# A change to a kernel

A Trainium2 kernel in raw Bass. Each change is traced through the code before it is run; then its result is given, and at the end why.

## The inputs

From the reference program:

~~~python
D_MODEL = 1024
BATCH = 1
SEQ = 256
DEPTH = 1
RET_HEADS = 8
RET_DK = 64
RET_DV = 128
RET_CHUNK = 128
ROPE_BASE = 10000.0
SB_HEADS = 8
SB_DH = 64
SB_BLOCK = 128
PEER_HEADS = 8
N_KEYS = 128
N_EXPERTS = N_KEYS * N_KEYS
PEER_TOPK = 16
PEER_DKEY = 256
PEER_CHUNK = 128
EPS = 1e-6
RET_QK = RET_HEADS * RET_DK
RET_V = RET_HEADS * RET_DV
SB_W = SB_HEADS * SB_DH
IN_SIZES = (RET_QK, RET_QK, RET_V, RET_V, SB_W, SB_W, SB_W, D_MODEL, D_MODEL)
IN_WIDTH = sum(IN_SIZES)
DEPTH_2 = 2
CHUNK = 64
N_MIXERS = 2
N_A_LAYERS = (DEPTH_2 + 1) // 2
N_B_LAYERS = DEPTH_2 // 2
SGU_CHUNK = 2 * CHUNK
SGU_HALF = D_MODEL
SGU_GROUPS = 16
SGU_GROUP_DIM = SGU_HALF // SGU_GROUPS
RWKV_HEAD_DIM = 64
RWKV_HEADS = D_MODEL // RWKV_HEAD_DIM
DECAY_LORA = 64
AAA_LORA = 64
GATE_LORA = 160
GN_EPS = 64e-5
N_SHIFT_MIX = 6
FFN_DIM = 2816
CONV_WIDTH = 3
RMS_EPS = 1e-6
_drawn_inputs = setup_inputs
def setup_inputs(seed=0):
    out = dict(first_inputs(seed))
    for name, value in second_inputs(seed + 1).items():
        if name != "x":
            out[name + "_2"] = value
    return out
def setup_inputs(seed=0):
    import zlib
    import numpy as np
    out = dict(_drawn_inputs(seed))
    spreads = {}
    factors = {'ret_k_norm': 2.995,
     'ret_group_norm': 2.78,
     'sb_q_norm': 3.978,
     'sb_k_norm': 4.257,
     'sgu_b_in_2': 3.666,
     'sgu_g_v_2': 5.213,
     'rwkv_w1_2': 8.0,
     'rwkv_w2_2': 8.0,
     'rwkv_a0_2': 3.331,
     'rwkv_a1_2': 8.0,
     'rwkv_a2_2': 8.0,
     'rwkv_k_k_2': 3.266,
     'rwkv_ln_w_2': 3.01,
     'rwkv_ln_b_2': 7.784,
     'ffn_conv_b_2': 3.216}
    for name, (base, spread) in spreads.items():
        noise = np.random.default_rng([zlib.crc32(name.encode()), seed]).standard_normal(out[name].shape)
        drawn = base * np.exp(spread * noise) if base else spread * noise
        out[name] = __import__('jax').numpy.asarray(drawn.astype(out[name].dtype))
    for name, factor in factors.items():
        out[name] = (out[name] * factor).astype(out[name].dtype)
    return out
~~~

## The kernel

This version passes the check below. Parts that the changes do not touch are left out, as marked.

~~~python
import numpy as np
import concourse.bass as bass
from concourse import mybir
P = 128
D = 1024
KT = D // P
SEQ = 256
TC = SEQ // P
HEADS = 8
DK = 64
DV = 128
N_KEYS = 128
# ... lines 13 to 16 left out
RCH = 64
NRC = SEQ // RCH
PAIRS = 8
# ... lines 20 to 30 left out
RQ, RK, RV, SQ, SK, SV, RG, GA, GB = 0, 512, 1024, 2048, 2560, 3072, 3584, 4608, 5632
# ... lines 32 to 34 left out
CONST_AT = {}
_at = 0
for _n, _w in CONST_PARTS:
    CONST_AT[_n] = (_at, _w)
# ... lines 39 to 44 left out
PARAM_AT = {}
# ... lines 46 to 50 left out
UNIT_W = 2048
RAW_SLOTS = 5
HI_SLOTS = 3
UNIT_PARTS = [("WIN", 26), ("BRET", 4), ("BSB", 2), ("WOUT", 4), ("WQ", 8), ("SV", 4), ("SU", 4), ("WS", 1), ("SOUT", 4),
              ("R", 4), ("K", 4), ("LORA1", 1), ("LORA2", 1), ("V", 4), ("GATE1", 1), ("GATE2", 1), ("WO", 4)]
UNIT_AT = {}
_at = 0
for _n, _w in UNIT_PARTS:
    UNIT_AT[_n] = _at
    _at += _w
N_UNITS = _at
WHOLE_UNITS = [UNIT_AT[_n] for _n in ("WS", "LORA1", "LORA2", "GATE1", "GATE2")]
SPLIT_UNITS = [n for n in range(N_UNITS) if n not in WHOLE_UNITS]
SLOT_OF = [n % RAW_SLOTS if n < UNIT_AT["R"] else (n - UNIT_AT["R"]) % RAW_SLOTS for n in range(N_UNITS)]
BEFORE = [max([m for m in range(n) if SLOT_OF[m] == SLOT_OF[n]], default=None) for n in range(N_UNITS)]
N_WIN = 13
ROWS_RING = 8
# ... lines 68 to 79 stand in the diff
    def __init__(self, eng, sem):
        self.eng, self.sem, self.n = eng, sem, 0
    def mark(self, ins):
        ins.then_inc(self.sem, 1)
        self.n += 1
    def sync(self):
        self.eng.wait_ge(self.sem, self.n)
# ... lines 87 to 89 left out
def build(nc, d_x, d_const, d_param, d_rows, d_ring, d_k12, d_u, d_v, d_up, d_down, d_brow, d_final, d_out, upto=99):
    plan = BankPlan()
    sems = {}
    def S(name):
        if name not in sems:
            sems[name] = nc.alloc_semaphore(name)
        return sems[name]
    base = (nc.sbuf_base + 31) // 32 * 32
    total = (nc.sbuf_base + nc.sbuf_bytes_remaining - base) // 4
    def view(name, at, shape, dt=F32):
        return nc.alloc_sbuf_tensor_at(name, [P] + list(shape), dt, offset=base + 4 * at)
    at = 0
# ... lines 102 to 115 left out
    XN_AT = at - TC * D
    XT = keep("XT", [KT, SEQ])
    XT_AT = at - KT * SEQ
    QK_GAIN_AT = at
    qk_gain = keep("qk_gain", [4, DK])
    stat = keep("stat", [512])
    EXTRA_AT = at
    at += 1536
    RING_AT = at
    SLOT_W = 2 * UNIT_W
    raw_at = [RING_AT + UNIT_W * n for n in range(RAW_SLOTS)]
    unit_raw = [view(f"unit_raw{n}", w, [UNIT_W]) for n, w in enumerate(raw_at)]
    unit_lo = [view(f"unit_lo{n}", w, [UNIT_W], F32R) for n, w in enumerate(raw_at)]
    HI_AT = RING_AT + RAW_SLOTS * UNIT_W
    unit_hi = [view(f"unit_hi{n}", HI_AT + UNIT_W * n, [UNIT_W], F32R) for n in range(HI_SLOTS)]
    ARENA_AT = RING_AT + (RAW_SLOTS + HI_SLOTS) * UNIT_W
# ... lines 132 to 135 left out
    def C(name):
        a, w = CONST_AT[name]
        return const[:, a:a + w]
# ... lines 139 to 142 left out
    ident = C("ident")
    decay = C("decay").rearrange("p (h i) -> p h i", h=HEADS)
    cos, sin = (C(n).rearrange("p (c f) -> p c f", c=TC) for n in ("cos", "sin"))
# ... lines 146 to 164 left out
    Y = proj[:, :, RQ:RQ + 1024]
# ... lines 166 to 205 left out
    MASKS_AT = CONST_AT["up_to"][0]
# ... lines 207 to 244 left out
    g_final = b_v
    def unit(name, n, shape=(KT, SEQ), dt=F32):
        return view(name, ARENA_AT + 2048 * n, list(shape), dt)
    XX = unit("XX", 0)
    MX = [unit("MX0", 1), unit("MX1", 2)]
    mx_lo = [unit("mx_lo0", 1, dt=F32R), unit("mx_lo1", 2, dt=F32R)]
    mx_hi = [unit("mx_hi0", 7, dt=F32R), unit("mx_hi1", 9, dt=F32R)]
    rT, kT, sgT, aaT, gT = (unit(n, 3 + i) for i, n in enumerate(("rT", "kT", "sgT", "aaT", "gT")))
    vst = unit("vst", 8, (NRC, PAIRS, DK))
    bonusT = unit("bonusT", 0)
    vtok = XN
    kkT, ssT, kfT, rateT = unit("kkT", 9), unit("ssT", 8), kT, bonusT
    clT = view("clT", DECAY_AT, [KT, SEQ])
    starts = view("starts", BROW_AT, [KT * SEQ])
    decT = clT
# ... lines 260 to 292 stand in the diff
    raw_loaded = [S(f"raw{i}_loaded") for i in range(RAW_SLOTS)]
    release = {}
    hi_made = {}
    def wait_loaded(eng, n):
        eng.wait_ge(raw_loaded[SLOT_OF[n]], 16 * (SLOT_OF[:n].count(SLOT_OF[n]) + 1))
# ... lines 298 to 308 stand in the diff
    def wait_x(eng, i, cs=range(TC)):
        for c in cs:
            if i == 0:
                eng.wait_ge(S(f"x{c}_loaded"), 16)
            elif i % 2:
                for j in range(2):
                    wait_drained(eng, ({1: "wo", 3: "so", 5: "wo2"}[i], j, c))
            else:
                eng.wait_ge(S("experts_added" if i == 2 else "ffn_added"), {2: 0, 4: 0, 6: 4}[i] + 2 * c + 2)
    def bc(ap, shape):
        return ap.to_broadcast([P] + list(shape))
    with nc.Block() as block:
# ... lines 321 to 336 stand in the diff
                return hi, lo, lambda: pe.wait_ge(S("unit_hi_ready"), h + 1), lambda: pe.wait_ge(S("unit_lo_ready"), h + 1)
            def whole_unit(n):
                wait_loaded(pe, n)
                return unit_raw[SLOT_OF[n]]
# ... lines 341 to 351 left out
            def rows(name, n, j, x_hi_, x_lo_, halves=2, arrived=None):
                outs = [fill((name, j, c)) for c in range(TC)]
                for half in range(halves):
                    hi, lo, wait_hi, wait_lo = parts(n + half, 4)
                    at_ = lambda x, k, c: x[:, 4 * half + k, c * P:(c + 1) * P]
# ... lines 357 to 395 left out
            def heads_turned(s):
                pe.wait_ge(S("qk_ready"), s + 1)
                for g in range(2):
                    o = fill(("qk", s, g))
                    for j in range(4):
                        m, c = 2 * g + j // 2, j % 2
                        at_ = (RQ, RK, SQ, SK)[s] + m * P
# ... lines 403 to 432 left out
            def stick_values(half):
# ... lines 434 to 436 left out
                for h in range(4):
                    r = slice(DK * (h % 2), DK * (h % 2) + DK)
                    at_ = (h // 2) * SEQ
# ... lines 440 to 684 left out
            for x, (name, after) in enumerate((("w2", "lw"), ("a2", "la"))):
                wait_drained(pe, (after,))
                for b in range(4):
                    o = fill((name, b))
                    for m in range(2):
                        at_ = 1024 * x + (2 * b + m) * P
# ... lines 691 to 693 left out
            pe.wait_ge(S("masks_loaded"), 16)
# ... lines 695 to 711 left out
            wait_drained(pe, ("lg",))
            for b in range(4):
                o = fill(("g2", b))
                for m in range(2):
                    at_ = (2 * b + m) * P
                    mm(o[:, m * SEQ:(m + 1) * SEQ], g2[:, at_:at_ + P], lora[:, 2, :], start=True, stop=False)
# ... lines 718 to 848 stand in the diff
                for c in range(NRC):
                    t = nc.tensor.transpose(o[0:DK, c * P:(c + 1) * P], ys[:, c, p, :], ident)
                full(("yt", p), t)
            def yg_arrived(k):
# ... lines 853 to 860 left out
        def _(sp):
            def load(n, free=False):
                if BEFORE[n] is not None and not free:
                    wait_released(sp, BEFORE[n])
                sp.dma_start(unit_raw[SLOT_OF[n]][:, :], d_ring[n]).then_inc(raw_loaded[SLOT_OF[n]], 16)
# ... lines 866 to 874 left out
            last = {1: UNIT_AT["BRET"], 2: UNIT_AT["WQ"]}.get(upto, UNIT_AT["SV"])
# ... lines 876 to 979 left out
        def _(act):
# ... lines 981 to 1019 left out
            def copy(name, dst):
                o = wait_filled(act, name)
                drain(name, A(dst, o[:, :], ACT.Copy))
# ... lines 1023 to 1165 left out
            def feed_forward(l):
                base_ = FBLOCKS * l
                at_ = PARAM_AT[f"conv{l}"]
# ... lines 1169 to 1260 left out
            A(ssT[:, :, :], ssT[:, :, :], ACT.Sqrt).then_inc(S("kk_sd"), 1)
# ... lines 1262 to 1265 left out
            A(sgT[:, :, :], sgT[:, :, :], ACT.Exp, scale=DECAY_SCALE).then_inc(S("exp_ready"), 1)
# ... lines 1267 to 1273 left out
            t.then_inc(S("bonus_scaled"), 1)
            o = wait_filled(act, ("lg",))
            A(lora[:, 2, :], o[:, 0:SEQ], ACT.Sigmoid)
            act.wait_ge(S("lora_zeroed"), 1)
# ... lines 1278 to 1296 stand in the diff
            copy(("y_", NRC - 1), ys[:, NRC - 1, :, :])
            act.wait_ge(S("ys_ms"), 2)
            A(stat[:, last_scale:160], stat[:, last_scale:160], ACT.Sqrt).then_inc(S("ys_sd"), 1)
            units_ahead(UNIT_AT["WO"] + 1)
# ... lines 1301 to 1310 left out
        def _(ve):
# ... lines 1312 to 1314 left out
            def norm_rows(i):
                wait_x(ve, i)
                ve.wait_ge(S("norm_ss"), 2 * i + 2)
                V.tensor_scalar(stat[:, 16 + 2 * i:18 + 2 * i], stat[:, 2 * i:2 * i + 2], 1.0 / D, EPS, ALU.mult, ALU.add).then_inc(S("norm_ms"), 1)
# ... lines 1319 to 1332 left out
            def lo_of(name, dst, hi, gain=None):
                o = wait_filled(ve, name)
                ve.wait_ge(S("turned_hi"), hi_made[name])
                for m in range(2):
                    src = o[:, m * SEQ:(m + 1) * SEQ]
# ... lines 1338 to 1343 left out
            def norm_split(i, gain, x_lo_):
                for b in range(4):
                    two = slice(2 * b, 2 * b + 2)
                    lo_of(("xt", i, b), x_lo_[:, two, :], x_hi[:, two, :], (gain, 2 * b))
            def copy(name, dst):
                o = wait_filled(ve, name)
                drain(name, V.tensor_copy(dst, o[:, :]))
# ... lines 1351 to 1361 left out
            def heads_view(s):
                at_ = (RQ, RK, SQ, SK)[s]
                return proj[:, :, at_:at_ + 512].rearrange("p c (h d) -> p c h d", h=HEADS)
            def head_norm(s):
# ... lines 1366 to 1384 left out
                x1, x2 = x[:, :, :, 0:half], x[:, :, :, half:DK]
# ... lines 1386 to 1424 left out
                V.tensor_copy(stat[:, 480:481], C("ones")[:, 0:1]).then_inc(S("stick_log_ready"), 1)
# ... lines 1426 to 1547 left out
            step.mark(V.tensor_copy(iota_bank[:, 0:N_KEYS], C("iota")))
            step(V.tensor_copy(ones_bank[:, :], bc(C("ones")[:, 0:1], [512])))
# ... lines 1550 to 1636 left out
            def feed_forward(l):
                base_ = FBLOCKS * l
                at_ = PARAM_AT[f"conv{l}"]
# ... lines 1640 to 1704 left out
            V.tensor_tensor_scan(flat(clT), starts[:, :], flat(sgT), 0.0, ALU.mult, ALU.add).then_inc(S("cl_ready"), 1)
            ve.wait_ge(S("cl_ready"), 1)
            V.tensor_tensor(sgT[:, :, :], clT[:, :, :], sgT[:, :, :], ALU.subtract).then_inc(S("cl_before_ready"), 1)
            for b in range(4):
                o = wait_filled(ve, ("kn", b))
                drain(("kn", b), V.tensor_scalar(ssT[:, 2 * b:2 * b + 2, :], o[:, :].rearrange("p (m t) -> p m t", m=2), 1e-24, None, ALU.max))
            ve.wait_ge(S("rate_ready"), 1)
            V.tensor_tensor(kfT[:, :, :], kT[:, :, :], rateT[:, :, :], ALU.mult).then_inc(S("kf_ready"), 1)
            ve.wait_ge(S("kk_sd"), 1)
            step(V.reciprocal(ssT[:, :, :], ssT[:, :, :]))
            V.tensor_tensor(kkT[:, :, :], kkT[:, :, :], ssT[:, :, :], ALU.mult).then_inc(S("kk_ready"), 1)
# ... lines 1716 to 1719 left out
            step.mark(V.scalar_tensor_tensor(kkT[:, :, :], kkT[:, :, :], -1.0, sgT[:, :, :], ALU.mult, ALU.mult))
            step.mark(V.tensor_copy(dec_end, decT[:, :, :].rearrange("p m (c t) -> p m c t", t=RCH)[:, :, :, RCH - 1]))
            ve.wait_ge(S("bonus_ready"), 1)
            step.mark(V.tensor_tensor(rT[:, :, :], rT[:, :, :], decT[:, :, :], ALU.mult))
# ... lines 1724 to 1746 stand in the diff
                step(V.tensor_reduce(each(64, c), ys[:, c, :, :], AX, ALU.add))
                V.tensor_scalar(each(64, c), each(64, c), 1.0 / DK, None, ALU.mult).then_inc(S("rows_mean_ready"), 1)
# ... lines 1749 to 1805 stand in the diff
            ve.wait_ge(S("ln_loaded"), 32)
            scale = stat[:, 96:128].rearrange("p (c m) -> p c m", c=NRC)
            def rows_variance(cs):
                w = slice(PAIRS * cs.start, PAIRS * cs.stop)
                V.tensor_scalar(stat[:, 128:160][:, w], stat[:, 96:128][:, w], 1.0 / DK, GN_EPS, ALU.mult, ALU.add).then_inc(S("ys_ms"), 1)
            def rows_scaled(cs, turn):
# ... lines 1812 to 1814 left out
                ve.wait_ge(S("rows_shift_ready"), cs.stop)
                for h in range(2):
                    m = slice(h * PAIRS // 2, (h + 1) * PAIRS // 2)
                    step(V.tensor_tensor(ys[:, cs, m, :], ys[:, cs, m, :], bc(scale[:, cs, m].unsqueeze(3), [cs.stop - cs.start, PAIRS // 2, DK]), ALU.mult))
                    V.tensor_tensor(ys[:, cs, m, :], ys[:, cs, m, :], vst[:, cs, m, :], ALU.add).then_inc(S("ys_ready"), 1)
            step.sync()
            early, late = slice(0, NRC - 1), slice(NRC - 1, NRC)
# ... lines 1822 to 1825 left out
            ve.wait_ge(S("rows_mean_ready"), NRC)
# ... lines 1827 to 1837 left out
            for p in range(PAIRS):
                o = wait_filled(ve, ("yt", p))
                src = o[0:DK, :].rearrange("v (c q t) -> v c q t", c=NRC, q=2)
# ... lines 1841 to 1855 left out
        def _(g):
# ... lines 1857 to 1901 left out
                    lo_up(i * 2 + 2, 0)
                    lo_down(i * 2 + 1, 1)
                lo_down(FBLOCKS - 1, 0)
            feed_forward(0)
# ... lines 1906 to 1911 stand in the diff
            units_lo(UNIT_AT["WO"])
            g.wait_ge(S("kf_ready"), 1)
# ... lines 1914 to 1930 stand in the diff
                y = ys[:, c, :, :]
                g.wait_ge(S("rows_mean_ready"), c + 1)
                mean = stat[:, 64 + PAIRS * c:64 + PAIRS * (c + 1)]
                step(TT(y, y, bc(mean.unsqueeze(2), [PAIRS, DK]), ALU.subtract))
                TT(ysq[:, c, :, :], y, y, ALU.mult).then_inc(S("rows_squared"), 1)
                g.wait_ge(S("rows_squared"), c + 1)
                step(TT(y, y, ln_w[:, :, :], ALU.mult))
            def rows_shift(c):
                wait_filled(g, ("y_", c))
                wait_drained(g, ("bo", c))
# ... lines 1941 to 1970 stand in the diff
def _constants():
    out = np.zeros((P, CONST_W), np.float32)
    def put(name, a):
        at, w = CONST_AT[name]
# ... lines 1975 to 1999 left out
def _layout(inputs):
    f = {k: np.asarray(v) for k, v in inputs.items()}
    z = np.float32
    def tiles(w, width=512):
# ... lines 2004 to 2006 left out
    rq, rk, rv, rg, sq, sk, sv, ga, gb = np.split(w_in, np.cumsum([512, 512, 1024, 1024, 512, 512, 512, 1024])[:8], axis=1)
# ... lines 2008 to 2011 left out
    for unit, n, at in ((lora1, "rwkv_w1_2", 0), (lora1, "rwkv_a1_2", 512), (gate1, "rwkv_g1_2", 0)):
# ... lines 2013 to 2064 left out
~~~

## The check

Each version is built for the chip and then run in the instruction-level simulator with its race detector on. The run must end, and the outputs must be finite and agree with the reference within bounds. A version can fail by a data race, a semaphore race, a deadlock, NaN or inf, wrong values, a read of memory that it has not written, or a refusal by the build. The simulator fills memory that was never written with NaN and refuses most reads of bytes that still belong to an earlier tile. The race detector takes semaphore waits and drains, with what follows from them, as order. Queue order serves between TensorE's matmuls and transposes, except in the row-tile case below; on another engine it does not order a compute instruction's write after an earlier compute instruction's read, whatever the distance. It also counts as data races, when nothing orders them, two engines on one PSUM bank and 32-partition quadrant, reads included; two matmuls from different row tiles of one tiling mode into one bank and quadrant; and two Pool instructions in which different Q7 cores both read or both write the same 16 partitions, the cores being counted from each operand's start partition. A wait on an engine's compute instruction covers its earlier compute instructions. Most reads of SBUF or PSUM bytes last written under another tensor's name are refused, padding included.

## Change 1, to the kernel above

~~~diff
--- before.py
+++ after.py
@@ -68,12 +68,14 @@
 class BankPlan:
     def __init__(self):
         self.uses = [0] * 8
+        self.fills = [0] * 8
         self.at = {}
         self.next = 0
-    def take(self, name):
+    def take(self, name, fills=1):
         b = self.next
         self.next = (b + 1) % 8
-        self.at[name] = (b, self.uses[b])
+        self.fills[b] += fills
+        self.at[name] = (b, self.uses[b], self.fills[b])
         self.uses[b] += 1
         return self.at[name]
 class Steps:
@@ -260,33 +262,41 @@
     incT = view("incT", XT_AT, [KT, SEQ])
     one_less_ka = stat[:, 360:360 + KT]
     lora = view("lora", EXTRA_AT, [4, SEQ])
-    spare_at = [raw_at[SLOT_OF[UNIT_AT["WO"] + i // 2]] + 1024 * (i % 2) for i in range(8)]
-    def twice(name, at_, i):
-        return [view(f"{name}{n}", w, [PAIRS, P]) for n, w in enumerate((at_, spare_at[i]))]
-    bd_a, bd_r = twice("bd_a", ARENA_AT + 2048 * 1, 0), twice("bd_r", ARENA_AT + 2048 * 1 + 1024, 1)
-    bd_b, bd_k, bd_n = (view(n, ARENA_AT + w, [PAIRS, P]) for n, w in (("bd_b", 2048 * 2), ("bd_k", 2048 * 2 + 1024), ("bd_n", 2048 * 5)))
-    BD = [bd_a[0], bd_r[0], bd_b, bd_k, bd_n, bd_a[1], bd_r[1]]
-    kslot = [HI_AT + 1024 * i for i in range(6)] + [raw_at[(SLOT_OF[UNIT_AT["WO"]] + 4) % RAW_SLOTS] + 1024 * i for i in range(2)]
-    m_xd, m_yd, m_ex, m_x2, m_y2, m_x4, m_y4 = (
-        view(n, kslot[i], [PAIRS, P]) for i, n in enumerate(("m_xd", "m_yd", "m_ex", "m_x2", "m_y2", "m_x4", "m_y4")))
-    m_r = twice("m_r", kslot[7], 2)
-    ak, rb = twice("ak", XT_AT, 3), twice("rb", XT_AT + 1024, 4)
-    rk_, btok = twice("rk_", XN_AT, 5), twice("btok", XN_AT + 1024, 6)
-    ktok = twice("ktok", ARENA_AT + 2048 * 5 + 1024, 7)
-    st8 = view("st8", EXTRA_AT, [PAIRS, DK])
-    rhs8 = view("rhs8", EXTRA_AT + 512, [PAIRS, DK])
-    u8 = view("u8", EXTRA_AT + 1024, [PAIRS, DK])
+    by_head = lambda name, at_, n=1: view(name, at_, [PAIRS, DK] if n == 1 else [PAIRS, n, DK])
+    chunk_at = [RING_AT + 3584 * c for c in range(NRC)]
+    rb_x = [by_head(f"rb_x{c}", w, 2) for c, w in enumerate(chunk_at)]
+    rk_ak = [by_head(f"rk_ak{c}", w + 1024, 2) for c, w in enumerate(chunk_at)]
+    m_inv, btok, ktok = ([by_head(f"{n}{c}", w + 2048 + 512 * i) for c, w in enumerate(chunk_at)] for i, n in enumerate(("m_inv", "btok", "ktok")))
+    SPARE_AT = RING_AT + 3584 * NRC
+    assert SPARE_AT + 1024 + 512 <= ARENA_AT
+    lane_at = [[ARENA_AT + 2048 + 512 * i for i in range(6)], [XN_AT + 512 * i for i in range(6)],
+               [ARENA_AT + 2048 * 5 + 512 * i for i in range(4)] + [SPARE_AT, SPARE_AT + 512]]
+    m_ex, m_y, m_x2, m_y2, m_x4, m_y4 = ([by_head(f"{n}{e}", w[i]) for e, w in enumerate(lane_at)] for i, n in enumerate(("m_ex", "m_y", "m_x2", "m_y2", "m_x4", "m_y4")))
+    st = [by_head("st0", EXTRA_AT), by_head("st1", SPARE_AT + 1024)]
+    rhs8 = by_head("rhs8", EXTRA_AT + 512)
+    u8 = by_head("u8", EXTRA_AT + 1024)
+    COMPACT_AT = CONST_AT["cos"][0]
+    iu_su, iu_su16 = (view(n, COMPACT_AT + P * i, [2, DK]) for i, n in enumerate(("iu_su", "iu_su16")))
+    eu_c, sl16_c = (view(n, COMPACT_AT + 2 * P + DK * i, [DK]) for i, n in enumerate(("eu_c", "sl16_c")))
+    assert COMPACT_AT + 3 * P <= MASKS_AT
+    ident_c = view("ident_c", CONST_AT["iota"][0], [DK])
+    compact = [(iu_su[:, 0, :], "iu"), (iu_su[:, 1, :], "su"), (iu_su16[:, 0, :], "iu"), (iu_su16[:, 1, :], "su16"),
+               (eu_c[:, :], "eu"), (sl16_c[:, :], "sl16"), (ident_c[:, :], "ident")]
     ys = const[:, DECAY_AT:DECAY_AT + 2048].rearrange("p (c m v) -> p c m v", c=NRC, m=PAIRS)
+    r_a = view("r_a", ARENA_AT + 2048 * 3, [7, KT, SEQ])
     ygT = unit("ygT", 0)
     yg_lo, yg_hi = unit("yg_lo", 0, dt=F32R), unit("yg_hi", 2, dt=F32R)
     ysq = view("ysq", BROW_AT, [NRC, PAIRS, DK])
     dec_end = stat[:, 256:256 + 32].rearrange("p (m c) -> p m c", m=PAIRS)
     bonus = stat[:, 320:320 + 32].rearrange("p (c m) -> p c m", c=NRC)
-    def bd_sources(c):
-        return (bd_a[c % 2], kkT), (bd_r[c % 2], rT), (bd_b, aaT), (bd_k, kfT), (bd_n, bonusT)
-    def bd_block(dst, src, c, par):
-        r = slice(DK * par, DK * par + DK)
-        return dst[r, :, RCH * par:RCH * par + RCH], src[r, :, c * RCH:(c + 1) * RCH]
+    def head(par):
+        return slice(DK * par, DK * par + DK)
+    def of_chunk(t, c):
+        return lambda r, p: t[r, p, c * RCH:(c + 1) * RCH]
+    def by_pair(t):
+        return lambda r, p: t[r, p, :]
+    def part_of(t, i):
+        return lambda r, p: t[r, p, i, :]
     PS = [nc.alloc_psum_tensor(f"bank{b}", [P, 512], F32) for b in range(8)]
     filled = [S(f"bank{b}_filled") for b in range(8)]
     drained = [S(f"bank{b}_drained") for b in range(8)]
@@ -298,11 +308,11 @@
     def wait_released(eng, n):
         eng.wait_ge(*release[n])
     def wait_filled(eng, name):
-        b, k = plan.at[name]
-        eng.wait_ge(filled[b], k + 1)
+        b, _, fills = plan.at[name]
+        eng.wait_ge(filled[b], fills)
         return PS[b]
     def wait_drained(eng, name):
-        b, k = plan.at[name]
+        b, k, _ = plan.at[name]
         eng.wait_ge(drained[b], k + 1)
     def drain(name, ins):
         ins.then_inc(drained[plan.at[name][0]], 1)
@@ -321,16 +331,16 @@
         @block.tensor
         def _(pe):
             mm = nc.tensor.matmul
-            def fill(name):
-                b, k = plan.take(name)
+            def fill(name, fills=1):
+                b, k, _ = plan.take(name, fills)
                 if k:
                     pe.wait_ge(drained[b], k)
                 return PS[b]
             def full(name, ins):
                 ins.then_inc(filled[plan.at[name][0]], 1)
             def release_when_filled(n, name):
-                b, k = plan.at[name]
-                release[n] = (filled[b], k + 1)
+                b, _, fills = plan.at[name]
+                release[n] = (filled[b], fills)
             def parts(n, kt):
                 h = SPLIT_UNITS.index(n)
                 hi, lo = (w[:, :].rearrange("p (k n) -> p k n", k=kt) for w in (unit_hi[h % HI_SLOTS], unit_lo[SLOT_OF[n]]))
@@ -718,131 +728,157 @@
                     t = mm(o[:, m * SEQ:(m + 1) * SEQ], g2[:, 1024 + at_:1024 + at_ + P], lora[:, 3, :], start=False, stop=True)
                 full(("g2", b), t)
             release_when_filled(UNIT_AT["GATE2"], ("g2", 3))
-            def products_half(b, name, lhs, rhs):
-                o = fill(name + (b,))
-                for j in range(4):
-                    t = mm(o[:, j * P:(j + 1) * P], lhs[:, 4 * b + j, :], rhs[:, 4 * b + j, :], start=True, stop=True)
-                full(name + (b,), t)
-            def turned_half(b, name, src):
-                o = fill(name + (b,))
-                for j in range(4):
-                    t = nc.tensor.transpose(o[:, j * P:(j + 1) * P], src[:, 4 * b + j, :], ident)
-                full(name + (b,), t)
-            def turned_of(name, src, result, c):
+            def full_by_heads(name, last):
+                for t in last:
+                    full(name, t)
+            def add_products(o, lhs, rhs, ps=range(PAIRS), width=DK, first=True, last=True, closed=True):
+                ends = [None, None]
+                for i, p in enumerate(ps):
+                    for par in range(2):
+                        r = head(par)
+                        start = first and (closed or i == 0)
+                        ends[par] = mm(o[r, i * width:(i + 1) * width], lhs(r, p), rhs(r, p), start=start, stop=last, skip_group_check=not closed)
+                return ends
+            def products(name, lhs, rhs):
+                full_by_heads(name, add_products(fill(name, 2), lhs, rhs))
+            def wide_products(name, lhs, rhs):
                 for b in range(2):
-                    wait_drained(pe, (name, c, b))
-                    turned_half(b, (result, c), src)
-            def products(name, lhs, rhs):
+                    full_by_heads(name + (b,), add_products(fill(name + (b,), 2), lhs, rhs, range(4 * b, 4 * b + 4), 2 * DK))
+            ident_of = lambda r, p: ident[r, r]
+            r_and_a = lambda c: lambda r, p: r_a[r, 0:7:6, p, c * RCH:(c + 1) * RCH]
+            a_of, r_of, b_of, k_of, n_of = (lambda c, t=t: of_chunk(t, c) for t in (kkT, rT, aaT, kfT, bonusT))
+            xd_of, ak_of = (lambda c, t=t: part_of(t[c], 1) for t in (rb_x, rk_ak))
+            rb_of, rk_of = (lambda c, t=t: part_of(t[c], 0) for t in (rb_x, rk_ak))
+            inv_of, bt_of, kt_of = (lambda c, t=t: by_pair(t[c]) for t in (m_inv, btok, ktok))
+            v_of = lambda c: lambda r, p: vst[r, c, p, :]
+            def made(c, *names):
+                for n in names:
+                    wait_drained(pe, (n, c))
+            def x_and_y(c):
+                products(("y", c), a_of(c), b_of(c))
+                wide_products(("x", c), b_of(c), r_and_a(c))
+            def squares(c, e):
+                made(c, "y")
                 for b in range(2):
-                    products_half(b, name, lhs, rhs)
-            def turned(name, src):
+                    wait_drained(pe, ("x", c, b))
+                products(("x2", c), by_pair(m_y[e]), xd_of(c))
+                products(("y2", c), xd_of(c), by_pair(m_y[e]))
+            def fourths(c, e):
+                made(c, "x2", "y2")
+                products(("x4", c), by_pair(m_y2[e]), by_pair(m_x2[e]))
+                products(("y4", c), by_pair(m_x2[e]), by_pair(m_y2[e]))
+                pe.wait_ge(S("r1_ready"), c + 1)
+                products(("r2", c), by_pair(m_y2[e]), inv_of(c))
+            def eighths(c, e):
+                made(c, "x4", "y4")
+                products(("y8", c), by_pair(m_x4[e]), by_pair(m_y4[e]))
+                made(c, "r2")
+                products(("r3", c), by_pair(m_y4[e]), inv_of(c))
+            def blocks_done(c):
+                made(c, "y8", "r3")
+                products(("r4", c), xd_of(c), inv_of(c))
+            def blocks_turned(c):
+                made(c, "r4")
+                products(("q", c), inv_of(c), ident_of)
+            def across(c, e):
+                made(c, "q")
+                products(("m", c), by_pair(m_x2[e]), by_pair(m_ex[e]))
+                products(("mT", c), by_pair(m_ex[e]), by_pair(m_x2[e]))
+            def across_squared(c, e):
+                made(c, "mT")
+                products(("w", c), by_pair(m_y2[e]), inv_of(c))
+                made(c, "m")
+                products(("m2t", c), by_pair(m_y[e]), by_pair(m_y2[e]))
+            def inverse(c, e):
+                made(c, "m2t", "w")
+                products(("tt", c), by_pair(m_x4[e]), inv_of(c))
+            def k_with_both(c):
+                wide_products(("ka", c), k_of(c), r_and_a(c))
+            def by_token(c):
+                products(("bt", c), b_of(c), ident_of)
+                products(("kt", c), k_of(c), ident_of)
+            def bonus_sums(c):
+                o = fill(("bo", c), 2)
+                full_by_heads(("bo", c), add_products(o, n_of(c), lambda r, p: C("ones")[r, 0:1], width=1))
+            def step_rhs(c):
                 for b in range(2):
-                    turned_half(b, name, src)
-            def both(name):
-                for b in range(2):
-                    wait_drained(pe, name + (b,))
+                    wait_drained(pe, ("ka", c, b))
+                o = fill(("rhs", c), 2)
+                add_products(o, ak_of(c), v_of(c), closed=False, last=False)
+                if c:
+                    pe.wait_ge(S("state_ready"), c)
+                full_by_heads(("rhs", c), add_products(o, a_of(c), by_pair(st[c % 2]), closed=False, first=False))
+            def step_u(c):
+                made(c, "tt", "rhs")
+                products(("u", c), inv_of(c), by_pair(rhs8))
+            def step_add(c):
+                made(c, "kt", "bt")
+                o = fill(("ds", c), 2)
+                add_products(o, kt_of(c), v_of(c), closed=False, last=False)
+                made(c, "u")
+                full_by_heads(("ds", c), add_products(o, bt_of(c), by_pair(u8), closed=False, first=False))
+            def step_out(c):
+                o = fill(("y_", c), 2)
+                add_products(o, r_of(c), by_pair(st[c % 2]), closed=False, last=False)
+                add_products(o, rk_of(c), v_of(c), closed=False, first=False, last=False)
+                made(c, "u")
+                full_by_heads(("y_", c), add_products(o, rb_of(c), by_pair(u8), closed=False, first=False))
             pe.wait_ge(S("vst_loaded"), 16 * 8)
             pe.wait_ge(S("state_zeroed"), 1)
-            def half_of(b, c, after, outs):
-                for n in after:
-                    wait_drained(pe, (n, c, b))
-                for n, lhs, rhs in outs:
-                    products_half(b, (n, c), lhs, rhs)
-            def step_rhs(c):
-                s = c % 2
-                for n in ("ak", "rb", "rk", "bt", "kt"):
-                    both((n, c))
-                if c:
-                    pe.wait_ge(S("state_ready"), c)
-                o = fill(("rhs", c))
-                for p in range(PAIRS):
-                    w = slice(p * DK, (p + 1) * DK)
-                    mm(o[:, w], bd_a[s][:, p, :], st8[:, p, :], start=True, stop=False)
-                    t = mm(o[:, w], ak[s][:, p, :], vst[:, c, p, :], start=False, stop=True)
-                full(("rhs", c), t)
-            def step_u(c):
-                both(("tt", c))
-                wait_drained(pe, ("rhs", c))
-                o = fill(("u", c))
-                for p in range(PAIRS):
-                    w = slice(p * DK, (p + 1) * DK)
-                    t = mm(o[:, w], m_r[c % 2][:, p, :], rhs8[:, p, :], start=True, stop=True)
-                full(("u", c), t)
-            def step_add(c):
-                s = c % 2
-                wait_drained(pe, ("u", c))
-                o = fill(("ds", c))
-                for p in range(PAIRS):
-                    w = slice(p * DK, (p + 1) * DK)
-                    mm(o[:, w], btok[s][:, p, :], u8[:, p, :], start=True, stop=False)
-                    t = mm(o[:, w], ktok[s][:, p, :], vst[:, c, p, :], start=False, stop=True)
-                full(("ds", c), t)
-            out_bank = []
-            def step_out(c, half):
-                s = c % 2
-                wait_drained(pe, ("u", c))
-                if half == 0:
-                    out_bank.append(fill(("y_", c)))
-                o = out_bank[-1]
-                for p in range(half * PAIRS // 2, (half + 1) * PAIRS // 2):
-                    w = slice(p * DK, (p + 1) * DK)
-                    mm(o[:, w], bd_r[s][:, p, :], st8[:, p, :], start=True, stop=False)
-                    mm(o[:, w], rb[s][:, p, :], u8[:, p, :], start=False, stop=False)
-                    t = mm(o[:, w], rk_[s][:, p, :], vst[:, c, p, :], start=False, stop=True)
-                if half:
-                    full(("y_", c), t)
-            for c in range(NRC):
-                a_, r_, inv = bd_a[c % 2], bd_r[c % 2], m_r[c % 2]
-                pe.wait_ge(S("bd_ready"), c + 1)
-                products(("x", c), bd_b, a_)
-                products(("ak", c), bd_k, a_)
-                products(("rb", c), bd_b, r_)
-                turned_of("x", m_xd, "y", c)
-                products(("rk", c), bd_k, r_)
-                turned(("bt", c), bd_b)
-                turned(("kt", c), bd_k)
-                o = fill(("bo", c))
-                for p in range(PAIRS):
-                    t = mm(o[:, p:p + 1], bd_n[:, p, :], C("ones")[:, 0:1], start=True, stop=True)
-                full(("bo", c), t)
-                for b in range(2):
-                    half_of(b, c, ("y",), (("x2", m_yd, m_xd),))
-                if c:
-                    step_rhs(c - 1)
-                turned_of("x2", m_x2, "y2", c)
-                for b in range(2):
-                    half_of(b, c, ("y2",), (("x4", m_y2, m_x2),))
-                for b in range(2):
-                    pe.wait_ge(S("r1_ready"), 2 * c + b + 1)
-                    half_of(b, c, (), (("r2", m_y2, inv),))
-                turned_of("x4", m_x4, "y4", c)
-                if c:
-                    step_u(c - 1)
-                for b in range(2):
-                    half_of(b, c, ("y4",), (("y8", m_x4, m_y4),))
-                    half_of(b, c, ("r2",), (("r3", m_y4, inv),))
-                for b in range(2):
-                    half_of(b, c, ("y8", "r3"), (("r4", m_xd, inv),))
-                if c:
-                    step_add(c - 1)
-                turned_of("r4", inv, "q", c)
-                if c:
-                    step_out(c - 1, 0)
-                for b in range(2):
-                    half_of(b, c, ("q",), (("m", m_x2, m_ex),))
-                if c:
-                    step_out(c - 1, 1)
-                turned_of("m", m_yd, "mt", c)
-                for b in range(2):
-                    half_of(b, c, ("mt",), (("m2t", m_yd, m_y2),))
-                for b in range(2):
-                    half_of(b, c, ("m2t",), (("v1", m_x4, inv),))
-                for b in range(2):
-                    half_of(b, c, ("v1",), (("tt", m_y2, inv),))
-            step_rhs(NRC - 1)
-            step_u(NRC - 1)
-            for half in range(2):
-                step_out(NRC - 1, half)
+            pe.wait_ge(S("chunks_ready"), 1)
+            first = range(3)
+            for c in first:
+                x_and_y(c)
+            for c in first:
+                squares(c, c)
+            for c in first:
+                fourths(c, c)
+            for c in first:
+                eighths(c, c)
+            for c in first:
+                blocks_done(c)
+            k_with_both(0)
+            for c in first:
+                blocks_turned(c)
+            k_with_both(1)
+            for c in first:
+                across(c, c)
+            for c in first:
+                across_squared(c, c)
+            k_with_both(2)
+            for c in first:
+                inverse(c, c)
+            for c in first:
+                by_token(c)
+                bonus_sums(c)
+            c = NRC - 1
+            x_and_y(c)
+            step_rhs(0)
+            squares(c, 0)
+            step_u(0)
+            fourths(c, 0)
+            step_add(0)
+            eighths(c, 0)
+            step_out(0)
+            blocks_done(c)
+            step_rhs(1)
+            blocks_turned(c)
+            k_with_both(c)
+            step_u(1)
+            across(c, 0)
+            step_add(1)
+            across_squared(c, 0)
+            step_out(1)
+            step_rhs(2)
+            inverse(c, 0)
+            by_token(c)
+            step_u(2)
+            bonus_sums(c)
+            step_add(2)
+            step_out(2)
+            step_rhs(3)
+            step_u(3)
+            step_out(3)
             for p in range(PAIRS):
                 pe.wait_ge(S("ys_ready"), 2 * p // PAIRS + 3)
                 o = fill(("yt", p))
@@ -1278,19 +1314,52 @@
             drain(("lg",), A(lora[0:32, 3, :], o[0:32, SEQ:2 * SEQ], ACT.Sigmoid))
             for b in range(4):
                 copy(("g2", b), gT[:, 2 * b:2 * b + 2, :])
-            for c in range(NRC):
-                def half_copy(b, name, dst):
-                    copy((name, c, b), dst[:, 4 * b:4 * b + 4, :])
-                for name, dst in (("y", (m_yd,) * 2), ("bt", btok), ("kt", ktok)):
-                    for b in range(2):
-                        half_copy(b, name, dst[c % 2])
+            first = range(3)
+            def copies(cs, name, dst):
+                for c in cs:
+                    copy((name, c), dst(c))
+            lane = lambda c: c % 3
+            of = lambda t: lambda c: t[lane(c)][:, :, :]
+            kept = lambda t: lambda c: t[c][:, :, :]
+            def out_rows(c):
+                copy(("y_", c), ys[:, c, :, :])
+            def squares(cs):
+                for c in cs:
+                    copies([c], "x2", of(m_x2))
+                    copies([c], "y2", of(m_y2))
+            def fourths(cs):
+                for c in cs:
+                    copies([c], "x4", of(m_x4))
+                    copies([c], "y4", of(m_y4))
+            def eighths(cs):
+                copies(cs, "y8", lambda c: rb_x[c][:, :, 1, :])
+            def by_token(c):
+                copies([c], "bt", kept(btok))
+                copies([c], "kt", kept(ktok))
+            def bonus_sums(c):
                 o = wait_filled(act, ("bo", c))
                 drain(("bo", c), A(bonus[:, c, :], o[:, 0:PAIRS], ACT.Copy))
-                for name, dst in (("x2", m_x2), ("y2", m_y2), ("x4", m_x4), ("y4", m_y4), ("y8", m_xd), ("q", m_x2), ("mt", m_y2), ("m2t", m_x4)):
-                    if name == "mt" and c:
-                        copy(("y_", c - 1), ys[:, c - 1, :, :])
-                    for b in range(2):
-                        half_copy(b, name, dst)
+            squares(first)
+            fourths(first)
+            eighths(first)
+            copies(first, "q", of(m_x2))
+            copies(first, "mT", of(m_y2))
+            copies(first, "m2t", of(m_x4))
+            for c in first:
+                by_token(c)
+                bonus_sums(c)
+            last = range(NRC - 1, NRC)
+            squares(last)
+            fourths(last)
+            eighths(last)
+            out_rows(0)
+            copies(last, "q", of(m_x2))
+            copies(last, "mT", of(m_y2))
+            copies(last, "m2t", of(m_x4))
+            out_rows(1)
+            by_token(NRC - 1)
+            bonus_sums(NRC - 1)
+            out_rows(2)
             last_scale = 128 + PAIRS * (NRC - 1)
             act.wait_ge(S("ys_ms"), 1)
             A(stat[:, 128:last_scale], stat[:, 128:last_scale], ACT.Sqrt).then_inc(S("ys_sd"), 1)
@@ -1724,23 +1793,18 @@
             step.mark(V.tensor_tensor(kfT[:, :, :], kfT[:, :, :], incT[:, :, :], ALU.mult))
             step.sync()
             ve.wait_ge(S("bonus_scaled"), 1)
-            V.tensor_copy(stat[:, 481:482], C("ones")[:, 0:1]).then_inc(S("bd_free"), 1)
-            for n, (dst, src) in enumerate(bd_sources(0)):
-                ve.wait_ge(S("bd_zeroed"), n + 1)
-                for par in range(2):
-                    t = V.tensor_copy(*bd_block(dst, src, 0, par))
-            t.then_inc(S("bd_ready"), 1)
-            quad = lambda o: o[:, :].rearrange("p (j n) -> p j n", j=4)
+            V.tensor_copy(stat[:, 481:482], C("ones")[:, 0:1]).then_inc(S("chunks_ready"), 1)
             eight = lambda o: o[:, :].rearrange("p (m v) -> p m v", m=PAIRS)
+            lane = lambda c: c % 3
             def step_copy(c, name, dst):
                 o = wait_filled(ve, (name, c))
                 drain((name, c), V.tensor_copy(dst[:, :, :], eight(o)))
             def step_state(c):
-                wait_filled(ve, ("y_", c))
                 o = wait_filled(ve, ("ds", c))
-                drain(("ds", c), V.tensor_tensor(st8[:, :, :], eight(o), st8[:, :, :], ALU.add))
+                new = st[(c + 1) % 2][:, :, :]
+                drain(("ds", c), V.tensor_tensor(new, eight(o), st[c % 2][:, :, :], ALU.add))
                 wait_drained(ve, ("ds", c))
-                V.tensor_tensor(st8[:, :, :], st8[:, :, :], bc(dec_end[:, :, c:c + 1], [PAIRS, DK]), ALU.mult).then_inc(S("state_ready"), 1)
+                V.tensor_tensor(new, new, bc(dec_end[:, :, c:c + 1], [PAIRS, DK]), ALU.mult).then_inc(S("state_ready"), 1)
             each = lambda a, c: stat[:, a + PAIRS * c:a + PAIRS * (c + 1)]
             def rows_mean(c):
                 wait_drained(ve, ("y_", c))
@@ -1749,57 +1813,74 @@
             def rows_squares(c):
                 ve.wait_ge(S("rows_squared"), c + 1)
                 step.mark(V.tensor_reduce(each(96, c), ysq[:, c, :, :], AX, ALU.add))
-            for c in range(NRC):
-                inv = m_r[c % 2]
-                def masked(b, name, *dst):
+            def masked(c, name, dst, mask):
+                o = wait_filled(ve, (name, c))
+                drain((name, c), V.tensor_tensor(dst[:, :, :], eight(o), bc(mask[:, :].unsqueeze(1), [PAIRS, DK]), ALU.mult))
+            def masked_pairs(c, name, dst, masks, across=None):
+                for b in range(2):
                     o = wait_filled(ve, (name, c, b))
-                    for n, (d, mask) in enumerate(dst):
-                        t = V.tensor_tensor(d[:, 4 * b:4 * b + 4, :], quad(o), bc(C(mask).unsqueeze(1), [4, P]), ALU.mult)
-                        if n == len(dst) - 1:
-                            drain((name, c, b), t)
-                        else:
-                            step.mark(t)
-                def summed(b, name, after=None):
-                    o = wait_filled(ve, (name, c, b))
-                    if after:
-                        wait_drained(ve, (after, c, b))
-                    r = inv[:, 4 * b:4 * b + 4, :]
-                    drain((name, c, b), V.tensor_tensor(r, quad(o), r, ALU.add))
-                def half_copy(b, name, dst):
-                    o = wait_filled(ve, (name, c, b))
-                    drain((name, c, b), V.tensor_copy(dst[:, 4 * b:4 * b + 4, :], quad(o)))
-                for b in range(2):
-                    masked(b, "x", (m_xd, "su16"), (m_ex, "eu"))
-                step.sync()
-                for b in range(2):
+                    two = o[:, :].rearrange("p (j n v) -> p j n v", j=4, n=2)
                     h = slice(4 * b, 4 * b + 4)
-                    V.tensor_tensor(inv[:, h, :], m_xd[:, h, :], bc(ident.unsqueeze(1), [4, P]), ALU.add).then_inc(S("r1_ready"), 1)
-                for name, dst, mask in (("ak", ak, "su"), ("rb", rb, "iu"), ("rk", rk_, "iu")):
-                    for b in range(2):
-                        masked(b, name, (dst[c % 2], mask))
-                if c:
-                    step_copy(c - 1, "rhs", rhs8)
-                ve.wait_ge(S("r1_ready"), 2 * c + 2)
-                for b in range(2):
-                    summed(b, "r2")
-                if c:
-                    step_copy(c - 1, "u", u8)
-                for b in range(2):
-                    summed(b, "r3", "r2")
-                for b in range(2):
-                    summed(b, "r4", "r3")
-                for b in range(2):
-                    half_copy(b, "m", m_yd)
-                if c:
-                    step_state(c - 1)
-                for b in range(2):
-                    summed(b, "v1", "r4")
-                for b in range(2):
-                    summed(b, "tt", "v1")
-                if c >= 1:
-                    rows_mean(c - 1)
-                if c >= 2:
-                    rows_squares(c - 2)
+                    t = V.tensor_tensor(dst[:, h, :, :], two, bc(masks[:, :, :].unsqueeze(1), [4, 2, DK]), ALU.mult)
+                    if across is not None:
+                        step.mark(t)
+                        t = V.tensor_tensor(across[:, h, :], two[:, :, 1, :], bc(eu_c[:, :].unsqueeze(1), [4, DK]), ALU.mult)
+                    drain((name, c, b), t)
+            def x_and_y(c):
+                masked(c, "y", m_y[lane(c)], sl16_c)
+                masked_pairs(c, "x", rb_x[c], iu_su16, across=m_ex[lane(c)])
+            def k_with_both(c):
+                masked_pairs(c, "ka", rk_ak[c], iu_su)
+            def summed(c, name, after=None):
+                o = wait_filled(ve, (name, c))
+                if after:
+                    wait_drained(ve, (after, c))
+                r = m_inv[c][:, :, :]
+                drain((name, c), V.tensor_tensor(r, eight(o), r, ALU.add))
+            ve.wait_ge(S("compact_ready"), len(compact))
+            first = range(3)
+            for c in first:
+                x_and_y(c)
+            for c in first:
+                ve.wait_ge(S("r1_ready"), c + 1)
+                summed(c, "r2")
+            for c in first:
+                summed(c, "r3", "r2")
+            for c in first:
+                summed(c, "r4", "r3")
+            k_with_both(0)
+            k_with_both(1)
+            for c in first:
+                step_copy(c, "m", m_y[lane(c)])
+            for c in first:
+                summed(c, "w", "r4")
+            k_with_both(2)
+            for c in first:
+                summed(c, "tt", "w")
+            c = NRC - 1
+            x_and_y(c)
+            step_copy(0, "rhs", rhs8)
+            step_copy(0, "u", u8)
+            ve.wait_ge(S("r1_ready"), c + 1)
+            summed(c, "r2")
+            step_state(0)
+            summed(c, "r3", "r2")
+            summed(c, "r4", "r3")
+            step_copy(1, "rhs", rhs8)
+            k_with_both(c)
+            step_copy(1, "u", u8)
+            step_copy(c, "m", m_y[lane(c)])
+            step_state(1)
+            summed(c, "w", "r4")
+            step_copy(2, "rhs", rhs8)
+            summed(c, "tt", "w")
+            step_copy(2, "u", u8)
+            rows_mean(0)
+            step_state(2)
+            rows_mean(1)
+            rows_squares(0)
+            rows_mean(2)
+            rows_squares(1)
             step_copy(NRC - 1, "rhs", rhs8)
             step_copy(NRC - 1, "u", u8)
             rows_squares(NRC - 2)
@@ -1906,6 +1987,9 @@
             if upto < 7:
                 return
             nc.gpsimd.memset(lora[:, 3, :], 0.0).then_inc(S("lora_zeroed"), 1)
+            g.wait_ge(S("masks_loaded"), 16)
+            for dst, name in compact:
+                nc.gpsimd.tensor_tensor(dst, C(name)[:, 0:DK], C(name)[:, DK:P], ALU.add).then_inc(S("compact_ready"), 1)
             nc.gpsimd.memset(starts[:, :], 1.0).then_inc(S("starts_ones"), 1)
             g.wait_ge(S("starts_ones"), 1)
             nc.gpsimd.memset(starts[:, :].rearrange("p (n t) -> p n t", t=RCH)[:, :, 0:1], 0.0).then_inc(S("starts_ready"), 1)
@@ -1914,17 +1998,8 @@
             for b in range(4):
                 wait_drained(g, ("r", b))
             nc.gpsimd.tensor_tensor(bonusT[:, :, :], rT[:, :, :], kfT[:, :, :], ALU.mult).then_inc(S("bonus_ready"), 1)
-            for n, t in enumerate(BD):
-                if n == 0:
-                    for c in range(TC):
-                        wait_filled(g, ("v", 1, c))
-                elif n == 2:
-                    wait_filled(g, ("lg",))
-                elif n == 4:
-                    g.wait_ge(S("bd_free"), 1)
-                nc.gpsimd.memset(t[:, :, :], 0.0).then_inc(S("bd_zeroed"), 1)
             wait_filled(g, ("g2", 3))
-            nc.gpsimd.memset(st8[:, :, :], 0.0).then_inc(S("state_zeroed"), 1)
+            nc.gpsimd.memset(st[0][:, :, :], 0.0).then_inc(S("state_zeroed"), 1)
             step = Steps(g, S("pool_steps"))
             TT = nc.gpsimd.tensor_tensor
             def rows_centred(c):
@@ -1941,30 +2016,17 @@
                 step(TT(vst[:, c, :, :], vst[:, c, :, :], bc(bonus[:, c, :].unsqueeze(2), [PAIRS, DK]), ALU.mult))
                 TT(vst[:, c, :, :], vst[:, c, :, :], ln_b[:, :, :], ALU.add).then_inc(S("rows_shift_ready"), 1)
             g.wait_ge(S("ln_loaded"), 32)
-            g.wait_ge(S("bd_zeroed"), len(BD))
-            for c in range(1, NRC):
-                wait_filled(g, ("bo", c - 1))
-                wait_filled(g, ("rk", c - 1, 1))
-                early, late = [], []
-                for dst, src in bd_sources(c):
-                    (late if dst in (bd_a[c % 2], bd_r[c % 2]) else early).append((dst, src))
-                for dst, src in early:
-                    for par in range(2):
-                        nc.gpsimd.tensor_copy(*bd_block(dst, src, c, par))
-                if c >= 2:
-                    wait_filled(g, ("y_", c - 2))
-                for dst, src in late:
-                    for par in range(2):
-                        t = nc.gpsimd.tensor_copy(*bd_block(dst, src, c, par))
-                t.then_inc(S("bd_ready"), 1)
-                if c >= 2:
-                    g.wait_ge(S("bd_ready"), c + 1)
-                    rows_shift(c - 2)
-                    rows_centred(c - 2)
-            for c in (NRC - 2, NRC - 1):
+            def first_sum(c):
+                for b in range(2):
+                    wait_drained(g, ("x", c, b))
+                TT(m_inv[c][:, :, :], rb_x[c][:, :, 1, :], bc(ident_c[:, :].unsqueeze(1), [PAIRS, DK]), ALU.add).then_inc(S("r1_ready"), 1)
+            g.wait_ge(S("compact_ready"), len(compact))
+            for c in range(NRC):
+                first_sum(c)
+            for c in range(NRC):
+                rows_shift(c)
                 if c < NRC - 1:
                     rows_centred(c)
-                rows_shift(c)
             units_lo(N_UNITS)
             if upto >= 8:
                 feed_forward(1)
~~~

### Trace

1. Hunks in order.
 - `BankPlan`: adds cumulative `fills`; `at` becomes (bank, use, fills).
 - Layout: block-diagonal buffers are replaced by per-head views `rb_x`, `rk_ak` ([PAIRS, 2, 64]) and `m_inv`, `btok`, `ktok` ([PAIRS, 64]) in the ring, lane buffers `m_ex` to `m_y4`, `st` twice, compact masks from the start of `cos` on and at `iota`, and a new view `r_a`.
 - `wait_filled`, `wait_drained`, `fill`, `release_when_filled`: follow the triple.
 - PE: products per 64-partition half; new order of chunks.
 - ACT: whole-bank copies in the new order, including `y8` into `rb_x` half 1.
 - DVE: `chunks_ready`, masked copies, sums, states.
 - Pool: `compact_ready` (7), `first_sum`, zeroing of `st[0]`; `bd_*` semaphores go.

2. Fill counts. A single fill adds 1; per-head products add 2 through `full_by_heads`. If a bank has had k single fills and then one double, `at` holds k+2 and `eng.wait_ge(filled[b], fills)` needs both ends. The next fill of the bank is gated by `pe.wait_ge(drained[b], k)`, so no later increment can stand in. Either order of the two halves gives the same total. Closed.

3. Row tiles. `mm(o[r, ...], lhs(r, p), rhs(r, p))` uses r = 0:64 or 64:128 for operands and output alike. Row tile 0 writes quadrants 0 and 1, row tile 64 writes 2 and 3, in every product. No two row tiles share a bank and quadrant.

4. Written bits. Closed products are complete with start=True each, so the Trainium skill's PSUM page, under which start clears bits and not data, leaves finished columns intact. With `closed=False`, `start = first and (closed or i == 0)`: pair 0 in each half clears the bits, pairs 1 to 7 overwrite onto clear bits, and the second pass has start=False and adds. For `y_`, passes two and three also add. Column ranges are 64 wide, total 512. The sums come out right.

5. Space. Each chunk takes 1024+1024+3·512 = 3584 words; four take 14336. `SPARE_AT + 1536` is 15872 past `RING_AT`, and the ring is 8·2048 = 16384. The lanes take 3072 words at unit 1, 3072 at `XN_AT`, and 2048 at unit 5 plus two spare parts. Their first writes follow a filled bank from PE, which itself waited for `vst_loaded` and `chunks_ready`. The WO load gates stand in left-out lines; nothing is concluded from them.

6. Compact masks. Pool waits `masks_loaded`, then seven adds of the two column halves give the [128, 64] forms if the masks are block diagonal. DVE and Pool both wait for 7 before reading. Whether `sl16` is in `CONST_PARTS` stands in left-out lines. Each compact view is written and read under its own name; `iu_su` is written in both halves.

7. Deadlock? Start: fills y0, x0a, x0b, y1, x1a, x1b, y2, x2a take banks in turn; x2b waits for y0, which DVE drains first. `squares(0)` waits y0 and x0, all drained in that order. `fourths(0)` waits x2 and y2 from ACT and `r1_ready` 1 from Pool, which needs only x0. Middle: r4 for 0 to 2, ka0, q, ka1, m/mT; DVE takes r4, ka0, ka1, m, w, ka2, tt and ACT takes q, mT, m2t, matching PE. Tail: DVE takes y3, x3, rhs0, u0, r2, state0, r3, r4, rhs1, ka3, u1, m, state1, w, rhs2, tt, u2; PE has rhs0, u0, r2, ds0, r3, y_0, r4, rhs1, q, ka3, u1, m, ds1, w, y_1, rhs2, tt, u2, ds2. `rhs1` needs `state_ready` 1, given before r3. `rows_mean(0)` needs ACT's y_0, which precedes ACT's q for chunk 3. No cycle in the printed order.

8. Reuse. `step_state(1)` writes `st[0]` after ds1 is filled; its readers on PE, rhs0 and y_0, are earlier there. `step_state(2)` writes `st[1]` after ds2, later than y_1. `u8` for chunk 1 is written after u1 filled, later than y_0's matmuls. `y8` overwrites `rb_x` half 1 after `fourths` waited for `r1_ready`, so Pool's read has ended. `m_y[0]` and `m_ex[0]` for chunk 3 follow y3 and x3, which follow `inverse(0)`. `rows_shift(c)` changes `vst` after y_c filled, the last reader. Each is ordered.

9. Who writes `r_a`? It is `view("r_a", ARENA_AT + 2048 * 3, [7, KT, SEQ])`, and `view` calls `nc.alloc_sbuf_tensor_at(name, ...)`, so it is a separate tensor with its own name. Index 0 covers unit 3, the bytes of `rT`; index 6 covers unit 9, the bytes of `kkT`. Addresses are right: 3+6 = 9, and stride 0:7:6 picks exactly those two.

10. Last writers of those bytes: `V.tensor_tensor(rT[:, :, :], rT[:, :, :], decT[:, :, :], ALU.mult)` under the name `rT`, and `V.scalar_tensor_tensor(kkT[:, :, :], kkT[:, :, :], -1.0, ...)` under `kkT`. No printed line writes through `r_a`, and the hunks that introduce it add only the read `r_a[r, 0:7:6, p, c * RCH:(c + 1) * RCH]`. Could some line between copy it over? DVE after these runs only the kfT work, `step.sync()`, and the `chunks_ready` copy to `stat`; a left-out line of the old kernel could not name `r_a`, which did not exist there.

11. The read: `wide_products(("x", c), b_of(c), r_and_a(c))` with c = 0, reached right after `chunks_ready` and the y0 products. For p = 0, par = 0 the moving operand is 64 tokens of `rT` bytes and 64 of `kkT` bytes, requested as `r_a`. The check refuses most reads of bytes last written under another tensor's name. Could `rT` and `r_a` count as one tensor, as `kfT` and `kT` do? No: `kfT = kT` is one Python object, `decT = clT` likewise, and `ys` is a slice of `const`; `r_a` is a new allocation. Values and ordering are right, but ownership is not.

12. Same question elsewhere: `rb_x`, `rk_ak`, `m_inv`, the lanes, `st`, `rhs8` and `u8` are written and read through the same views. `a_of`, `r_of`, `b_of`, `k_of`, `n_of` use the original names. Only `r_a` stands out; `k_with_both` repeats it.

13. Weighing. Counts, banks, bits, order and progress close on the printed lines. The `r_a` read happens on every schedule, in the first chunk's first wide product, before any output. The forecast is a refused read of memory held under another tensor's name. The remaining doubt lies in left-out lines and in how strictly names are held.

Verdict before the run: it reads memory that it has not written, or goes out of bounds (chance of passing: 15 in 100).

### Result

The version read memory that it had not written, or went out of bounds.

~~~text
RuntimeError: Attempt to read data for sbuf tensor r_a_236 (id: 193) accessed memory that's potentially conflicting with
  - rT_176 (line 102, 
~~~

## Trying a fix

Steps 9 to 11 found it: the refused read is `r_a_236` (id 193), and line 102 belongs to `rT_176`, where the message is cut. Each product can read `rT` and `kkT` by name; splitting `wide_products` mends `x` and `ka` together without overlaying units 4 to 8.

~~~diff
--- before.py
+++ after.py
@@ -284,5 +284,4 @@
                (eu_c[:, :], "eu"), (sl16_c[:, :], "sl16"), (ident_c[:, :], "ident")]
     ys = const[:, DECAY_AT:DECAY_AT + 2048].rearrange("p (c m v) -> p c m v", c=NRC, m=PAIRS)
-    r_a = view("r_a", ARENA_AT + 2048 * 3, [7, KT, SEQ])
     ygT = unit("ygT", 0)
     yg_lo, yg_hi = unit("yg_lo", 0, dt=F32R), unit("yg_hi", 2, dt=F32R)
@@ -744,7 +743,12 @@
             def wide_products(name, lhs, rhs):
                 for b in range(2):
-                    full_by_heads(name + (b,), add_products(fill(name + (b,), 2), lhs, rhs, range(4 * b, 4 * b + 4), 2 * DK))
+                    o = fill(name + (b,), 2)
+                    for i in range(4):
+                        for n, one in enumerate(rhs):
+                            at_ = (2 * i + n) * DK
+                            ends = add_products(o[:, at_:at_ + DK], lhs, one, [4 * b + i])
+                    full_by_heads(name + (b,), ends)
             ident_of = lambda r, p: ident[r, r]
-            r_and_a = lambda c: lambda r, p: r_a[r, 0:7:6, p, c * RCH:(c + 1) * RCH]
+            r_and_a = lambda c: (r_of(c), a_of(c))
             a_of, r_of, b_of, k_of, n_of = (lambda c, t=t: of_chunk(t, c) for t in (kkT, rT, aaT, kfT, bonusT))
             xd_of, ak_of = (lambda c, t=t: part_of(t[c], 1) for t in (rb_x, rk_ak))
~~~

Every read of the two tensors now carries the name of its writer. Pair i keeps columns 128i to 128i+127, r first, so the masks still fit. Each 64-column product is closed, and the last two matmuls end the two halves, so a bank still gets two increments. No space is added. The risk is a second fault, in left-out load gates or the new order, that the early refusal hid. Chance of passing: 77 in 100.

The patched version failed with a data race.

~~~text
RaceCondition: Single-core race (core 0)
READ(const_49) without proper synchronization with prior op WRITE(const_49) which is Pool instruction #382, but this READ is only synchronized with Pool instructions through #381.
Prior Instruction I-14185 :  PL TensorTensor wait:S[rows_squared]>=3 out=[dt.float32@const_49_set+1408:[[3712, 128], [1, 512]]] in=[dt.float32@const_49_set+1408:[[3712, 128], [1, 512]], dt.float32@ln_w_125_set:[[512, 128], [1, 512]]] op=AluOpType.mult  update:S[pool_steps]++1
Current Instruction I-13435 : DVE TensorTensor wait:S[rows_shift_ready]>=3 out=[dt.float32@const_49_set+384:[[3712, 128], [512, 3], [1, 256]]] in=[dt.float32@const_49_set+384:[[3712, 128], [512, 3], [1, 256]], dt.float32@stat_56_set+96:[[512, 128], [8, 3], [1, 4], [0, 64]]] op=AluOpType.mult  update:S[dve_steps]++1
~~~

### A second try, on top of the first

The first cause held: the refused read is gone and a race it hid shows. Pool instruction 382, I-14185, scales `ys` by `ln_w` at `const` word 1408, which is 384 plus two chunks of 512: chunk 2, the last line of `rows_centred(2)`. The DVE read I-13435 covers three chunks from word 384 in `rows_scaled` and waits only for `rows_shift_ready` 3. The old loop ran `rows_centred(2)` before `rows_shift(2)`, so that count covered both. The change's last Pool loop puts the shift first, and its third increment precedes the scaling; the wait reaches Pool instruction 381 only. The repair must put each centring before its shift. Swapping them in that loop needs no new semaphore and leaves the left-out lines their counts.

~~~diff
--- before.py
+++ after.py
@@ -2029,7 +2029,7 @@
                 first_sum(c)
             for c in range(NRC):
-                rows_shift(c)
                 if c < NRC - 1:
                     rows_centred(c)
+                rows_shift(c)
             units_lo(N_UNITS)
             if upto >= 8:
~~~

The third `rows_shift_ready` now follows the scaling of chunk 2, so the wait for 3 covers all Pool writes to the early rows. `rows_mean` needs no shift, and each shift needs only its filled `y_` bank and drained `bo` bank, so no cycle appears. `rows_squared` counts keep their order. What remains is another race, likely at a left-out load gate for the ring. Chance of passing: 82 in 100.

The patched version passed the check.

The pass confirms that both patches together close the two faults in the simulator, in code not run on a chip. "The repair must put each centring before its shift" is too strong: only chunk 2 needed it or another wait, since the kernel before the change ran `rows_shift` first for chunks 0 and 1. Nor is it the wait for `rows_shift_ready` 3 that reaches Pool instruction 381. That wait covers Pool only through the last line of `rows_shift(2)`, before all of `rows_centred(2)`. The order through 381 comes from the DVE's earlier wait for `rows_squared` 3 in `rows_squares(NRC - 2)`, whose increment stands on the square just before the scaling.

The swap puts `rows_shift(0)` behind the wait for `rows_mean_ready` 1 in `rows_centred(0)`; the split gives up the 128-column moving operand. The race that the second try expected at a left-out load gate did not appear.

## Why change 1 failed

The check ties bytes to the tensor name of their last write; earlier, products read block-diagonal copies under their own names. For the second fault, a wait on an engine's compute instruction covers that one and its earlier compute instructions, not later ones; the old last loop's order protected it.

On a chip the first read had right addresses: its 12288-element step is below the 32768 that the Trainium skill's SBUF page reports as too large, and PE's wait for `chunks_ready` orders the read after the writes. The second is a real missing order.

The trace in hindsight. The forecast was right about the first failure, and steps 9 to 11 decided it and hold. Step 13, however, says that order closes on the printed lines, and the second run shows that it does not. Step 8 follows `vst` through `rows_shift` but leaves out the rows in `ys`, where the new Pool order moved the centring of chunk 2 behind the increment that stood for it.

Step 5 left the WO load gates open, and step 6 left open `sl16` and the block-diagonal form of the masks. The patched version leaves those lines as they were and passes, which supports them in the simulator. It also leaves unchanged the fill totals, the banks and the order of the fills on PE and the copies on ACT and DVE that steps 2 to 7 trace. Step 12 was right that `k_with_both` repeats the first fault.

To carry over. When a change adds a view over bytes that other named tensors already hold, find who writes those bytes under the new name before its first read; right addresses and right semaphores alone do not satisfy this check. When a change reorders an engine's loop, list for each count waited on elsewhere the reads and writes that the waiter needs it to cover, and see that they still stand before its increment or that another wait orders them.
